# A change to a kernel

A Trainium2 kernel in Tile. Each change is traced through the code before it is run; then its result is given, and at the end why.

## The inputs

From the reference program:

~~~python
D_MODEL = 1024
BATCH = 1
SEQ = 2048
DEPTH = 1
HEAD_DIM = 64
N_HEADS = D_MODEL // HEAD_DIM
N_SB_HEADS = N_HEADS // 2
N_CA_HEADS = N_HEADS - N_SB_HEADS
D_SB = N_SB_HEADS * HEAD_DIM
D_CA = N_CA_HEADS * HEAD_DIM
D_IN = 3 * D_SB + 3 * D_CA
D_FF = 4 * D_MODEL
CHUNK = 64
LEFT_CHUNKS = 8
BAND = (LEFT_CHUNKS + 1) * CHUNK
REL_CLIP = 128
N_REL = 2 * REL_CLIP + 1
Q_BLOCK = 128
EPS = 1e-6
NEG_INF = -1e30
kernel_name = "hybrid_stickbreak_chunkrel_adaln_encoder"
_drawn_inputs = setup_inputs
def setup_inputs(seed: int = 0) -> dict:
    key = jax.random.key(seed)
    ks = jax.random.split(key, 16)
    f32 = jnp.float32
    x = jax.random.normal(ks[0], (BATCH, SEQ, D_MODEL), f32)
    c = jax.random.normal(ks[1], (BATCH, D_MODEL), f32)
    g_norm1 = 1.0 + 0.01 * jax.random.normal(ks[2], (DEPTH, D_MODEL), f32)
    w_in = jax.random.normal(ks[3], (DEPTH, D_MODEL, D_IN), f32) * D_MODEL ** -0.5
    g_q = 1.0 + 0.01 * jax.random.normal(ks[4], (DEPTH, HEAD_DIM), f32)
    g_k = 1.0 + 0.01 * jax.random.normal(ks[5], (DEPTH, HEAD_DIM), f32)
    rel_bias = 0.1 * jax.random.normal(ks[6], (DEPTH, N_CA_HEADS, N_REL), f32)
    w_o = jax.random.normal(ks[7], (DEPTH, D_MODEL, D_MODEL), f32) * D_MODEL ** -0.5
    g_norm2 = 1.0 + 0.01 * jax.random.normal(ks[8], (DEPTH, D_MODEL), f32)
    w1 = jax.random.normal(ks[9], (DEPTH, D_MODEL, D_FF), f32) * D_MODEL ** -0.5
    w2 = jax.random.normal(ks[10], (DEPTH, D_FF, D_MODEL), f32) * D_FF ** -0.5
    w_ada = jax.random.normal(ks[11], (DEPTH, D_MODEL, 6 * D_MODEL), f32) * (0.5 * D_MODEL ** -0.5)
    b_ada = 0.01 * jax.random.normal(ks[12], (DEPTH, 6 * D_MODEL), f32)
    return {"x": x, "c": c, "g_norm1": g_norm1, "w_in": w_in, "g_q": g_q, "g_k": g_k,
            "rel_bias": rel_bias, "w_o": w_o, "g_norm2": g_norm2, "w1": w1, "w2": w2,
            "w_ada": w_ada, "b_ada": b_ada}
def setup_inputs(seed=0):
    import zlib
    import numpy as np
    out = dict(_drawn_inputs(seed))
    spreads = {}
    factors = {'g_norm1': 8.0, 'g_q': 8.0, 'g_k': 8.0, 'rel_bias': 8.0, 'g_norm2': 8.0, 'b_ada': 3.443}
    for name, (base, spread) in spreads.items():
        noise = np.random.default_rng([zlib.crc32(name.encode()), seed]).standard_normal(out[name].shape)
        drawn = base * np.exp(spread * noise) if base else spread * noise
        out[name] = __import__('jax').numpy.asarray(drawn.astype(out[name].dtype))
    for name, factor in factors.items():
        out[name] = (out[name] * factor).astype(out[name].dtype)
    return out
~~~

## The kernel

This version passes the check below. Parts that the changes do not touch are left out, as marked.

~~~python
from contextlib import ExitStack
from itertools import product
import concourse.bass as bass
import concourse.tile as tile
from concourse import mybir
from concourse.masks import make_identity
from concourse._compat import with_exitstack
F32 = mybir.dt.float32
F32R = mybir.dt.float32r
BF16 = mybir.dt.bfloat16
AF = mybir.ActivationFunctionType
ALU = mybir.AluOpType
AX = mybir.AxisListType
PSUM = bass.MemoryType.PSUM
DRAM = bass.MemoryType.DRAM
P = 128
S = 2048
D = 1024
HD = 64
NH = 8
DFF = 4096
KT = D // P
TB = 512
NTB = S // TB
CW = 256
# ... lines 26 to 33 left out
class Banks:
    def __init__(self, *homes):
        self.homes = list(homes)
    def tile(self, shape, dtype, tag, name):
        pl, tag, bufs = self.homes.pop(0)
        self.homes.append((pl, tag, bufs))
        return pl.tile(shape, dtype, tag=tag, name=name, bufs=bufs)
class Later:
    def __init__(self):
        self.jobs = []
    def add(self, ticks, job):
        self.jobs.append([ticks, job])
    def tick(self):
        for j in self.jobs:
            j[0] -= 1
        now = [j for j in self.jobs if j[0] <= 0]
        self.jobs = [j for j in self.jobs if j[0] > 0]
        for j in now:
            j[1]()
    def flush(self):
        while self.jobs:
            self.jobs.pop(0)[1]()
@with_exitstack
def encoder_kernel(ctx, tc, xT, c, g1, g2, w_in, w_rest, gqk, bias, w_o, w1, w2, w_ada, b_ada, out):
    nc = tc.nc
    act, dve, pool, sp = nc.scalar, nc.vector, nc.gpsimd, nc.sync
    pe = Ordered(tc, nc.tensor)
    osp = Ordered(tc, nc.sync)
    WIN = 640
    cpool = ctx.enter_context(tc.tile_pool(name="cpool", bufs=1))
    dram = ctx.enter_context(tc.tile_pool(name="dram", bufs=1, space=DRAM))
    rp = ctx.enter_context(tc.tile_pool(name="rp", bufs=2))
    rows = {}
    ring = ctx.enter_context(tc.tile_pool(name="ring", bufs=3))
    padr = ctx.enter_context(tc.tile_pool(name="padr", bufs=1, side="right"))
    padr.tile([P, 56], F32, tag="pad", name="padr")
    pz = ctx.enter_context(tc.tile_pool(name="pz", bufs=4, space=PSUM))
    zb, db = (pz, "z", 4), (pz, "ps", 2)
    dense = Banks(db)
    hx = ctx.enter_context(ExitStack())
    hxp = hx.enter_context(tc.tile_pool(name="hxp", bufs=KT))
    def scratch(name, shape, *counts):
        return {i: dram.tile(shape, F32, name=name + "_".join(map(str, i))) for i in product(*map(range, counts))}
    scr_q = scratch("scr_q", [P, 2, TB], 2, NTB, NH // 2)
    scr_k = scratch("scr_k", [2, P, TB], 2, NTB, NH // 2)
    scr_v = scratch("scr_v", [NH // 2, P, TB // P, 2 * HD], 2, NTB, 2)
    scr_m = scratch("scr_m", [P, 2, TB], NTB, KT)
    scr_x = scratch("scr_x", [P, TB], NTB, KT)
# ... lines 82 to 88 stand in the diff
    vcol = cpool.tile([P, 2, NH // 2, 4 * NTB], F32, name="vcol")[:, 0]
    pool.memset(vcol, 0.0)
    ones = cpool.tile([P, P], F32, name="ones")
    pool.memset(ones, 1.0)
    zero = cpool.tile([P, 1], F32, name="zero")
    pool.memset(zero, 0.0)
    mhalf = cpool.tile([P, 2 * NH], F32, name="mhalf")
    pool.memset(mhalf, -0.5)
    gcol = cpool.tile([P, 2, KT], F32, name="gcol")
    gqk_sb = cpool.tile([P, 2], F32, name="gqk_sb")
    gqk_s = cpool.tile([P, 2], F32, name="gqk_s")
    bcol = cpool.tile([P, 6 * KT], F32, name="bcol")
    mod = cpool.tile([P, 6 * KT], F32, name="mod")
    aff = cpool.tile([P, 2, KT], F32, name="aff")
    cols = cpool.tile([P, 184], F32, name="cols")
    pool.memset(cols, 0.0)
    small = {t: [cols[:, 8 * (4 * i + j) : 8 * (4 * i + j) + 1] for j in range(4)] for i, t in enumerate(("m0", "m1", "l", "r"))}
    def column(tag):
        small[tag].append(small[tag].pop(0))
        return small[tag][-1]
    later = Later()
    def split(hi, lo, src, lo_eng=None):
        act.copy(hi, src)
        (lo_eng or dve).tensor_tensor(lo, src, hi.bitcast(F32), op=ALU.subtract)
    def rsqrt(y, v, t):
        n = v.shape[-1]
        pool.tensor_tensor(y, v, mhalf[:, :n], op=ALU.pow)
        pool.tensor_tensor(t, y, y, op=ALU.mult)
        pool.tensor_tensor(t, t, v, op=ALU.mult)
        pool.tensor_scalar(t, t, -0.5, 1.5, op0=ALU.mult, op1=ALU.add)
        pool.tensor_tensor(y, y, t, op=ALU.mult)
    def norm_sums(pl, src, tg, eng=None):
        acc = pl.tile([P, TB], F32, tag="nsa", name=f"nsa{tg}")
        for k in range(KT):
            x = src(k)
# ... lines 124 to 131 left out
        pv = pp.tile([P, TB], F32, tag="ps", name=f"pv{tg}")
# ... lines 133 to 139 left out
        if meanwhile:
            meanwhile()
        dg = pl.tile([P, 4, P], F32, tag="ndg", name=f"ndg{tg}", bufs=1)
        dve.tensor_tensor(
            dg, ident.unsqueeze(1).to_broadcast([P, 4, P]), y.unsqueeze(2).to_broadcast([P, 4, P]), op=ALU.mult
        )
        return dg
    def norm_spread(pp, dg, tg):
        pr = pp.tile([P, TB], F32, tag="ps", name=f"pr{tg}")
        for i in range(4):
            pe.matmul(pr[:, i * P : (i + 1) * P], ones, dg[:, i, :], start=True, stop=True)
        return pr
    def norm_apply(which, x, k, dst, pl, tg):
        j = 3 * which * KT + k
        a, b = aff[:, which, k : k + 1], mod[:, j : j + 1]
        hi, lo = dst[k][:, 0, :], dst[k][:, 1, :]
        act.activation(x, x, AF.Identity, scale=a, bias=b)
        split(hi, lo, x)
    def mm3(ps, st_hi, st_lo, mv_hi, mv_lo, first, last, more=False):
        pe.matmul(ps, st_hi, mv_hi, start=first, stop=False, skip_group_check=more)
        pe.matmul(ps, st_hi, mv_lo, start=False, stop=False, skip_group_check=more)
        pe.matmul(ps, st_lo, mv_hi, start=False, stop=last, skip_group_check=more)
    def store_qk(kind, ca, ps, st, pair, tb, g=None):
        if g is None:
            split(st[:, 0, :], st[:, 1, :], ps)
        else:
            act.activation(st[:, 0, :], ps, AF.Copy, scale=g)
            dve.scalar_tensor_tensor(st[:, 1, :], ps, g, st[:, 0, :].bitcast(F32), op0=ALU.mult, op1=ALU.subtract)
        at = (ca, tb, pair)
        sp.dma_start(scr_k[at].rearrange("l d t -> d l t") if kind else scr_q[at], st.bitcast(F32))
    def store_v(ca, ps, pl, hf, tb, t2, nm):
        sv = pl.tile([P, 4, 2, 2, HD], F32R, tag="st", name=f"sv{nm}")
        split(sv[:, :, :, 0, :], sv[:, :, :, 1, :], ps.rearrange("p (t h d) -> p h t d", t=2, d=HD))
        sp.dma_start(
# ... lines 174 to 188 stand in the diff
        dve.scalar_tensor_tensor(xr, ps, mod[:, 2 * KT + n : 2 * KT + n + 1], xr, op0=ALU.mult, op1=ALU.add)
        stores.append(lambda: sp.dma_start(scr_x[g, n], xr))
    def load_residual(g, n, pl):
        xr = temp(f"xr{g}_{n}") if drain else pl.tile([P, TB], F32, tag="xr", name=f"xr{g}_{n}")
        sp.dma_start(xr, xT[n * P : (n + 1) * P, g * TB : (g + 1) * TB])
        return xr
    CAQK, VALS = (6, 8), (4, 10)
    WT = 9
    pa, er = ctx.enter_context(ExitStack()), ctx.enter_context(ExitStack())
    if True:
        xp = er.enter_context(tc.tile_pool(name="xp", bufs=KT + 2, side="right"))
        adaw = er.enter_context(tc.tile_pool(name="adaw", bufs=4, side="right"))
        hp = er.enter_context(tc.tile_pool(name="hp", bufs=1, side="right"))
        np_ = pa.enter_context(tc.tile_pool(name="np_", bufs=2))
        padn = pa.enter_context(tc.tile_pool(name="padn", bufs=1))
        padn.tile([P, 32], F32, tag="pad", name="padn")
        stp = pa.enter_context(tc.tile_pool(name="stp", bufs=6))
        wp = pa.enter_context(tc.tile_pool(name="wp", bufs=WT))
        ppc = er.enter_context(tc.tile_pool(name="ppC", bufs=1, space=PSUM))
        pp, pq = Banks(zb), Banks(db)
        cb = stp.tile([P, D], F32, tag="bg", name="cb", bufs=2)
        cg = stp.tile([P, D], F32, tag="bg", name="cg", bufs=2)
        cs = ppc.tile([P, D], F32, name="cs")
        def ada_column(j, wa):
            m = mod[:, j : j + 1]
            dve.tensor_tensor_reduce(wa, wa, cs, 1.0, bcol[:, j : j + 1], ALU.mult, ALU.add, m)
        behind = Later()
        norms = Later()
        def ada(j):
            wa = adaw.tile([P, D], F32, tag="wa", name=f"wa{j}")
            sp.dma_start(wa, w_ada[j * P : (j + 1) * P, :])
            behind.add(4, lambda: ada_column(j, wa))
        def affine(which):
            sc = mod[:, (3 * which + 1) * KT : (3 * which + 2) * KT]
            dve.scalar_tensor_tensor(aff[:, which, :], sc, 1.0, gcol[:, which, :], op0=ALU.add, op1=ALU.mult)
        raws, wts, free = {}, {}, [WT]
        def load_raw(key, m, q=None):
            p = key[1]
            if p < 4:
                raws[key, 0] = ring.tile([P, KT, CW], F32, tag="r8", name=f"wr{key[0]}_{p}")
                src = w_in[p]
            else:
                raws[key, m] = ring.tile([P, KT // 2, TB], F32, tag="r8", name=f"wr{key[0]}_{p}_{m}")
                src = w_rest[p // 2 - 2][:, m * KT // 2 : (m + 1) * KT // 2, :]
            (q or sp).dma_start(raws[key, m], src)
# ... lines 234 to 236 left out
        def four(w):
            return w.rearrange("p a (b c) -> p a b c", c=CW)
        def weight_parts(key, m):
            f, p = key
            w = w_tile(f"{f}_{p}_{m}")
            wts.setdefault(key, []).append(w)
            if p < 4:
                src = raws[key, 0][:, 2 * m : 2 * m + 2, :]
                hi, lo = (four(w)[:, :, l, :] for l in range(2))
            else:
                src = raws[key, m // 4][:, m % 4, :]
                hi, lo = w[:, 0, :], w[:, 1, :]
            split(hi, lo, src)
            if f == 2 and p > 1:
                behind.add(1, lambda: act.dma_start(scr_w[p,][:, 2 * m : 2 * m + 2], four(w).bitcast(F32)))
            if f == 0 and p in VALS:
                for c in range(2):
                    behind.add(
                        2 + m // 4,
                        lambda c=c: sp.dma_start(
                            scr_w[p + c,][:, m, :, :], w[:, :, c * CW : (c + 1) * CW].bitcast(F32)
# ... lines 258 to 264 left out
        def pump():
            while coming and free[0]:
                weight_parts(*coming.pop(0))
        scales = []
        def scale_last():
            for x in scales:
                x[0] += 1
            while scales and scales[0][0] == 2:
                scales.pop(0)[1]()
        def stage(nm):
            return stp.tile([P, 2, TB], F32R, tag="st", name=f"st{nm}")
        def project(key, tb, ht, last):
            f, piece = key
            nm = f"{f}_{piece}_{tb}"
            if piece < 4:
                kind, hf = divmod(piece, 2)
                for n in range(2):
                    ps = pp.tile([P, TB], F32, tag="ps", name=f"pq{nm}_{n}")
                    cl = slice(n * P, (n + 1) * P)
# ... lines 284 to 292 left out
                    store_qk(kind, 0, ps, stage(f"{nm}_{n}"), hf * 2 + n, tb)
# ... lines 294 to 296 left out
            qh = []
            for tt in range(4):
                ps = pp.tile([P, TB], F32, tag="ps", name=f"pt{nm}_{tt}")
                tl = slice(tt * P, (tt + 1) * P)
                if last and tt == 3:
                    pump()
                for k in range(KT):
                    mm3(ps, ht[k][:, 0, tl], ht[k][:, 1, tl], *weight_of(key, k), k == 0, k == KT - 1)
                    if last and tt == 3:
# ... lines 306 to 308 left out
                if kind == 2 and not ca:
                    step_values(tb, tt, ps, nm)
                    yield
                    continue
                if kind == 2:
                    if tt % 2 == 0:
                        svs = [
                            stp.tile([P, NH // 2, 2, 2, HD], F32R, tag="st", name=f"sv{nm}_{tt}_{hf}") for hf in range(2)
                        ]
                    for hf, sv in enumerate(svs):
                        half = ps[:, hf * CW : (hf + 1) * CW].rearrange("p (h d) -> p h d", d=HD)
                        split(sv[:, :, tt % 2, 0, :], sv[:, :, tt % 2, 1, :], half)
                        if tt % 2:
                            sp.dma_start(
                                scr_v[ca, tb, hf][:, :, tt - 1 : tt + 1, :].rearrange("h p t e -> p h (t e)"),
                                sv.rearrange("p h t l d -> p h (t l d)").bitcast(F32),
                            )
                    yield
                    continue
                sq = np_.tile([P, TB], F32, tag="nsq", name=f"csq{nm}_{tt}")
                act.activation(sq, ps, AF.Square)
                v = np_.tile([P, NH], F32, tag="cv", name=f"cv{nm}_{tt}")
                dve.tensor_reduce(v, sq.rearrange("p (h d) -> p h d", d=HD), axis=AX.X, op=ALU.add)
                dve.tensor_scalar(v, v, 1.0 / HD, EPS, op0=ALU.mult, op1=ALU.add)
                y = np_.tile([P, NH], F32, tag="cy", name=f"cy{nm}_{tt}")
                t = np_.tile([P, NH], F32, tag="ct", name=f"ct{nm}_{tt}")
                rsqrt(y, v, t)
                def scale(tt=tt, ps=ps, y=y):
                    q = stp.tile([P, TB], F32, tag="qh", name=f"qh{nm}_{tt}", bufs=6)
                    qh.append(q)
                    dve.tensor_tensor(
                        q.rearrange("p (h d) -> p h d", d=HD), ps.rearrange("p (h d) -> p h d", d=HD),
                        y.unsqueeze(2).to_broadcast([P, NH, HD]), op=ALU.mult,
                    )
                scales.append([0, scale])
                if tt == 3:
                    def turn(n):
                        pt = pq.tile([P, TB], F32, tag="ps", name=f"px{nm}_{n}")
                        for i in range(4):
                            pe.transpose(pt[:, i * P : (i + 1) * P], qh[i][:, n * P : (n + 1) * P], ident)
                        store_qk(kind, 1, pt, stage(f"{nm}_{n}"), n, tb, gqk_s[:, kind : kind + 1])
# ... lines 350 to 373 stand in the diff
                        stp.tile([P, NH // 2, 2, 2, HD], F32R, tag="st", name=f"sv{nm}_{t}_{hf}") for hf in range(2)
                    ]
                for hf, sv in enumerate(halves):
                    half = nx[:, hf * CW : (hf + 1) * CW].rearrange("p (h d) -> p h d", d=HD)
# ... lines 378 to 388 stand in the diff
            def rest():
                hi, lo = (stp.tile([P, KT, P], F32R, tag="st", name=f"wo{x}{n}") for x in "hl")
                split(hi, lo, raw)
                for l, w in enumerate((hi, lo)):
                    sp.dma_start(scr_wo[n,][:, l, :, :], w.bitcast(F32))
            behind.add(4, rest)
        def prepare_bias(h):
            b = stp.tile([P, WIN], F32, tag="bg", name=f"b{h}", bufs=2)
            sp.dma_start(b, bias[h])
            def rest():
                pool.memset(b[0:HD, WIN - HD :], NEG)
                pool.memset(b[HD:P, 0:HD], NEG)
                sp.dma_start(scr_b[h,], b)
            behind.add(4, rest)
        xts, hts = {}, {}
        jobs = [(0, 3, 3), (0, 6, 3), (0, 6, 2), (2, 3, 2), (2, 2, 2), (0, 8, 3), (0, 8, 2), (2, 0, 2), (2, 1, 2)]
        jobs += [(0, p, t) for p in (4, 10) for t in (3, 2)]
        jobs += [(1, p, t) for p, t in ((6, 1), (6, 0), (8, 1), (8, 0), (4, 1))]
        keys = list(dict.fromkeys((f, p) for f, p, _ in jobs))
        loads = [(key, m) for key in keys for m in range(1 if key[1] < 4 else 2)]
        count = {key: 4 if key[1] < 4 else KT for key in keys}
        def load_raws(*q):
            while loads and len(raws) - sum(len(wts.get(k, ())) >= (4 if k[1] < 4 else 4 * m + 4) for k, m in raws) < 3:
                load_raw(*loads.pop(0), *q)
        def load_x(tb, q=None):
            xts[tb] = []
            for k in range(KT):
                xt = xp.tile([P, TB], F32, tag="xt", name=f"xt{tb}_{k}")
                (q or sp).dma_start(xt, xT[k * P : (k + 1) * P, tb * TB : (tb + 1) * TB])
                xts[tb].append(xt)
        def start_norm(tb, wait, more):
            tg = f"a{tb}"
            acc = norm_sums(np_, lambda k: xts[tb][k], tg)
            def second():
# ... lines 423 to 429 left out
        def end_norm(tb, ht):
            hts[tb] = ht
            for k, x in enumerate(xts[tb]):
                b = mod[:, k : k + 1]
                act.activation(ht[k][:, 0, :], x, AF.Identity, bias=b)
                dve.scalar_tensor_tensor(
                    ht[k][:, 1, :], x, b, ht[k][:, 0, :].bitcast(F32), op0=ALU.add, op1=ALU.subtract
# ... lines 437 to 440 left out
                return [hxp.tile([P, 2, TB], F32R, tag="hx", name=f"ht{tb}_{k}") for k in range(KT)]
# ... lines 442 to 445 left out
        load_x(3, osp)
        osp.dma_start(cb, c.partition_broadcast(P))
        osp.dma_start(bcol, b_ada)
        osp.dma_start(gcol[:, 0, :], g1)
        first = (2, 0, 1)
        wraw, adas = [], {}
        def load_first(k):
            if k % 2 == 0:
                wraw.append(ring.tile([P, 2, 3, CW], F32, tag="r8", name=f"wf{k}"))
            osp.dma_start(wraw[-1][:, k % 2], w_in[0:3, :, k, :].rearrange("g p c -> p g c"))
            for j in (KT + k, k):
                adas[j] = adaw.tile([P, D], F32, tag="wa", name=f"wa{j}")
                osp.dma_start(adas[j], w_ada[j * P : (j + 1) * P, :])
# ... lines 459 to 475 left out
        wide = hp.tile([P, KT, 2, 2, CW], F32R, tag="hp", name="wide")
        w2s = [four(w_tile(f"first_{m}")) for m in range(4)]
        pss = [b.tile([P, TB], F32, tag="ps", name=f"pq{p}_3_{n}") for b, (p, n) in zip((pp, pp, pq) * 2, product(first, range(2)))]
# ... lines 479 to 489 left out
            first_x(k)
        for k in range(KT):
            if k + 2 < KT:
                load_first(k + 2)
            if k + 1 < KT:
                for j in (KT + k + 1, k + 1):
                    ada_column(j, adas[j])
                first_scale(k + 1)
            if k:
                norm_apply(0, xts[3][k], k, hts[3], np_, "a3")
            if k + 2 < KT:
                first_w(k + 2)
            if k + 4 < KT:
                first_x(k + 4)
            if k == KT - 3:
                load_raw(*loads.pop(0), osp)
                load_x(2, osp)
            if k == KT - 1:
                for m in range(4):
                    weight_parts((0, 3), m)
            for m, p in enumerate(first):
                hi, lo = [w2s[k // 2][:, k % 2, l] if p == 2 else wide[:, k, l, p] for l in range(2)]
                for n in range(2):
                    cl = slice(n * P, (n + 1) * P)
                    mm3(
                        pss[2 * m + n], hi[:, cl], lo[:, cl], hts[3][k][:, 0, :], hts[3][k][:, 1, :],
                        k == 0, k == KT - 1,
                    )
        free[0] += 4
        sp = osp
        load_raws()
        for m, p in enumerate(first):
            for n in range(2):
                grp, hf = divmod(p, 2)
# ... lines 524 to 530 stand in the diff
            todo.insert(6 * i + 5, (4.4, lambda i=i: prepare_wo(i)))
        credit = 0.0
        start_norm(2, 2, 2)
        def hook(job, n):
            if (job, n) == ((0, 3, 3), 1):
                dve.tensor_scalar_mul(gqk_s[:, 0:1], gqk_sb[:, 0:1], 0.125)
                dve.tensor_copy(gqk_s[:, 1:2], gqk_sb[:, 1:2])
                for p in range(2):
                    sp.dma_start(scr_w[p,], wide[:, :, :, p, :].bitcast(F32))
            if (job, n) == ((0, 6, 3), 2):
                norms.flush()
                end_norm(2, h_tile(2))
            if (job, n) == ((0, 6, 2), 1):
                load_x(1)
            if (job, n) == ((0, 4, 3), 0):
                start_norm(1, 5, 3)
            if (job, n) == ((0, 10, 2), 0):
                norms.flush()
                end_norm(1, h_tile(1))
                load_x(0)
                behind.add(2, lambda: start_norm(0, 3, 2))
            if (job, n) == ((1, 6, 1), 2):
                norms.flush()
                end_norm(0, h_tile(0))
            if (job, n) == ((1, 6, 0), 1):
                sp.dma_start(scr_h, whole[0].bitcast(F32))
        def run_job(n):
            nonlocal credit
            key, t = jobs[n][:2], jobs[n][2]
            last = n + 1 == len(jobs) or jobs[n + 1][:2] != key
            load_raws()
            if last and key != keys[-1]:
                after = keys[keys.index(key) + 1]
                coming.extend((after, m) for m in range(len(wts.get(after, ())), count[after]))
            bank = project(key, t, hts[t], last)
            for b in range(2 if key[1] < 4 else 4):
                hook(jobs[n], b)
                next(bank)
                behind.tick()
                norms.tick()
                later.tick()
                credit += (2.4 if key[0] else 1.65) if key[1] > 3 else 1.0 * key[0]
                while todo and credit > 0:
                    cost, job = todo.pop(0)
# ... lines 575 to 581 left out
        for _, job in todo:
            job()
        todo.clear()
        behind.flush()
# ... lines 586 to 588 left out
    if True:
        kp0 = ph.enter_context(tc.tile_pool(name="kp0", bufs=3, side="right"))
# ... lines 591 to 594 left out
        ldq = osp
        sp = nc.sync
        held = kp0.tile([P, TB], F32, tag="held", name="held", bufs=1)
# ... lines 598 to 602 left out
        def load_q(ca, h, g):
            q = kp0.tile([P, 2, TB], F32R, tag="q", name=f"q{ca}_{h}_{g}")
            r = (h % 2) * HD
            for dup in range(2):
                ldq.dma_start(q[dup * HD : (dup + 1) * HD, :, :].bitcast(F32), scr_q[ca, g, h // 2][r : r + HD])
            return q
        def load_k(ca, h, tb, n, nm):
            k = (kp1 if ca else kp0).tile([P, n * TB], F32R, tag=f"k{ca}", name=f"k{ca}_{h}_{nm}")
            r = (h % 2) * HD
            for i in range(n):
                for l in range(2):
                    ldq.dma_start(
                        k[l * HD : (l + 1) * HD, i * TB : (i + 1) * TB].bitcast(F32),
                        scr_k[ca, tb + i, h // 2][l, r : r + HD],
                    )
            return k
        def load_v(ca, h, tb, n, nm):
            v = (kp1 if ca else kp0).tile([P, n * TB // P, 2 * HD], F32R, tag=f"v{ca}", name=f"v{ca}_{h}_{nm}", bufs=3 if ca == 0 else 2)
            for i in range(n):
                ldq.dma_start(
                    v[:, i * 4 : i * 4 + 4].bitcast(F32),
                    scr_v[ca, tb + i, h // 4][h % 4],
                )
            return v
        def finish(u):
            r = (u.h % 2) * HD
            q = HD - r
# ... lines 630 to 632 left out
            act.copy(tmp[r : r + HD, :], u.acc[q : q + HD, :])
            act.copy(o[r : r + HD, :], u.acc[r : r + HD, :])
            if u.h % 2:
                soon.append(lambda: total(u, o, tmp))
        def total(u, o, tmp):
            pool.tensor_tensor(o, o, tmp, op=ALU.add)
            if not u.ca:
                c = vcol[:, u.h // 2, 4 * u.g : 4 * u.g + 4].unsqueeze(2).to_broadcast([P, 4, P])
                o4 = o.rearrange("p (t c) -> p t c", c=P)
                pool.tensor_tensor(o4, o4, c, op=ALU.add)
            soon.append(lambda: keep(u, o))
        def keep(u, o):
# ... lines 645 to 648 left out
            if u.ca and u.h == NH - 1 and u.g > 0:
                filler.append(Filler(outproj, u.g))
        pend = {}
        class Unit:
# ... lines 653 to 664 left out
            def parts(self, j):
# ... lines 666 to 670 left out
                cols = slice(q0 * P, q1 * P)
                split(wh[:, cols], wl[:, cols], wt[:, cols])
                self.wt[j] = (wh, wl, cols, kb)
            def values(self, j):
# ... lines 675 to 677 left out
                wh, wl, cols, kb = self.wt.pop(j)
                end = self.last and j == len(self.blocks) - 1
                pe.matmul(self.acc[:, cols], self.v[:, kb, :], wh[:, cols], start=self.first and j == 0, stop=False)
                pe.matmul(self.acc[:, cols], self.v[:, kb, :], wl[:, cols], start=False, stop=end)
                if end:
                    soon.append(lambda: finish(self))
        class SB(Unit):
            ca = 0
            def __init__(self, h, g, c):
                self.c = c
                super().__init__(h, g, c == g, c == NTB - 1)
# ... lines 689 to 699 left out
            def load_values(self):
                if self.c == 0:
                    assert {(0, hf, j) for hf in range(2) for j in range(2)} <= stepped
                self.v = load_v(0, self.h, self.c, 1, f"{self.g}_{self.c}")
            def scores(self, qi):
# ... lines 705 to 708 left out
                qs = slice(qi * P, (qi + 1) * P)
                pe.matmul(z[:, :n], self.q[:, 0, qs], self.k[:, c0:], start=True, stop=False)
                pe.matmul(z[:, :n], self.q[:, 1, qs], self.k[:, c0:], start=False, stop=True)
            def soft1(self, qi):
# ... lines 713 to 725 left out
                self.ws.append((pt, c0))
# ... lines 727 to 731 left out
        class CA(Unit):
            ca = 1
            def __init__(self, h, g):
                super().__init__(h, g, True, True)
                self.weight = 0.9 * (1 if g < NTB - 1 else 0.55)
                self.nk = min(2 * TB, S - g * TB)
# ... lines 738 to 750 left out
            def scores(self, qi):
                nm = f"{self.nm}_{qi}"
                n, hn = self.size(qi)
                if qi == 0 and n > hn:
                    self.tails = pz.tile([P, TB], F32, tag="z", name=f"ct{nm}")
                    for i in range(STEPS):
                        t = self.tails[:, i * P : (i + 1) * P]
                        ks = slice(i * P + TB, i * P + WIN)
# ... lines 759 to 761 left out
                ks = slice(qi * P, qi * P + hn)
# ... lines 763 to 774 left out
            def soft1(self, qi):
# ... lines 776 to 780 left out
                self.s, m = self.sm.pop(qi)
# ... lines 782 to 787 left out
            def soft2(self, qi):
# ... lines 789 to 794 left out
                self.ws.append(e)
# ... lines 796 to 798 left out
                first.append(scale)
# ... lines 800 to 804 left out
        class Filler:
            def __init__(self, make, *x):
                self.tiles = []
                self.gen = make(self, *x)
                self.src = next(self.gen)
            def fetch(self, n):
                while len(self.tiles) < n:
                    pl = (hx2, hxp, hxp)[turn[0] % 3]
                    turn[0] += 1
                    for k in range(len(self.tiles), len(self.tiles) + KT // 2):
                        t = pl.tile([P, 2, TB], F32R, tag="hx", name=f"fx{turn[0]}_{k}")
                        sp.dma_start(t.bitcast(F32), self.src(k))
                        self.tiles.append(t)
            def ahead(self):
                if self.src:
                    self.fetch(KT // 2)
            def moving(self):
                if self.src:
                    self.fetch(KT)
                return self.tiles
        def fill_qkv(self, tb, ht, pieces):
# ... lines 826 to 828 left out
            def load(piece, i):
                w = ring.tile([P, KT // 2, 2, CW], F32R, tag="r8", name=f"fw{tb}_{piece}_{i}")
# ... lines 831 to 834 left out
            for n, piece in enumerate(pieces):
                grp, hf = divmod(piece, 2)
                w, nxt = nxt, []
                for j in range(2):
                    if n == len(pieces) - 1 and j:
                        yield "ahead"
                    nm = f"f{tb}_{piece}_{j}"
                    ps = dense.tile([P, TB], F32, tag="ps", name=f"p{nm}")
                    last = 0 if grp < 2 else 1
                    for tt in range(last + 1):
                        tl = slice((2 * j + tt) * P, (2 * j + tt + 1) * P)
                        for k in range(KT):
                            if n + 1 < len(pieces) and j and tt == last and k in (0, 4):
                                nxt.append(load(pieces[n + 1], k // 4))
                            wk = w[k // 4][:, k % 4]
                            for i, (a, b) in enumerate(((0, 0), (0, 1), (1, 0))):
                                flags = {"start": k == 0 and i == 0, "stop": k == KT - 1 and i == 2}
                                if grp < 2:
                                    pe.matmul(ps, wk[:, a, j * P : (j + 1) * P], ht[k][:, b, :], **flags)
                                    yield 1.0
                                else:
                                    pe.matmul(ps[:, tt * CW : (tt + 1) * CW], ht[k][:, b, tl], wk[:, a, :], **flags)
                                    yield 0.5
                    def keep():
                        if grp < 2:
                            st = fp.tile([P, 2, TB], F32R, tag="st", name=f"st{nm}")
                            store_qk(grp, 0, ps, st, hf * 2 + j, tb)
                        elif grp == 2:
                            late_values(tb, hf, j, ps, nm)
                        else:
                            store_v(grp // 3, ps, fp, hf, tb, j, nm)
                        if j:
                            have.add((piece, tb))
                    yield keep
# ... lines 869 to 892 stand in the diff
            def load(n):
                w = ring.tile([P, 2, KT, P], F32R, tag="r8", name=f"ow{g}_{n}")
                sp.dma_start(w.bitcast(F32), scr_wo[n,])
                return w
            mx = self.moving()
            ws = [load(0), load(1)]
            rx = load_residual(g, 0, xrp)
            yield "wait"
            for n in range(KT):
                w, xr = ws.pop(0), rx
                if g == 1:
                    resident[n] = w
                if n + 2 < KT:
                    ws.append(load(n + 2))
                if n + 1 < KT:
                    rx = load_residual(g, n + 1, xrp)
                else:
                    yield "ahead"
                ps = dense.tile([P, TB], F32, tag="ps", name=f"po{g}_{n}")
                for k in range(KT):
                    for i, (l, m) in enumerate(((0, 0), (0, 1), (1, 0))):
                        pe.matmul(
                            ps, w[:, l, k, :], mx[k][:, m, :], start=k == 0 and i == 0, stop=k == KT - 1 and i == 2
                        )
                        yield 1.0
                yield lambda n=n, ps=ps, xr=xr: finish_row(g, n, ps, xr)
        def finish_row(g, n, ps, xr):
            residual(g, n, ps, xr)
            if g < 2 and drain:
                return
            stores.pop()()
            if g < 2:
                return
            def square():
                sq = rows[g] if n == 0 else op.tile([P, TB], F32, tag="otmp", name=f"sq{g}_{n}")
                act.activation(sq, xr, AF.Square)
                if n:
                    soon.append(lambda: add(sq))
            def add(sq):
                pool.tensor_tensor(rows[g], rows[g], sq, op=ALU.add)
                if n == KT - 1:
                    later.add(3, second)
            def second():
                dg = norm_rstd(op, dense, rows[g], f"m{g}")
                later.add(5, lambda: third(dg))
            def third(dg):
                pr = dense.tile([P, TB], F32, tag="ps", name=f"prm{g}")
                for i in range(4):
                    pe.matmul(pr[:, i * P : (i + 1) * P], ones, dg[:, i, :], start=True, stop=True)
                later.add(1, lambda: dve.tensor_copy(rows[g], pr))
            if n == 0:
                rows[g] = rp.tile([P, TB], F32, tag="r", name=f"r{g}")
            soon.append(square)
# ... lines 946 to 950 left out
        for g in range(NTB - 1, -1, -1):
            units += [SB(h, g, c) for h in range(NH) for c in range(g, NTB)]
            units += [CA(h, g) for h in range(NH)]
# ... lines 954 to 960 left out
        def fill(part):
# ... lines 962 to 965 left out
            while credit >= 1 and filler and not rest:
                got = next(filler[0].gen, None)
                if got is None:
                    filler.pop(0)
                elif got == "ahead":
                    for f in filler[1:2]:
                        f.ahead()
                elif callable(got):
                    soon.append(got)
                    rest = 1
                elif got in RESTS:
# ... lines 977 to 1002 left out
        behind.flush()
        later.flush()
        pa.close()
        hx2 = hx.enter_context(tc.tile_pool(name="hx2", bufs=KT // 2))
        xrp = hx.enter_context(tc.tile_pool(name="xrp", bufs=3))
# ... lines 1008 to 1011 left out
        fp = ph.enter_context(tc.tile_pool(name="fp", bufs=3))
# ... lines 1013 to 1015 left out
        for i in range(len(steps) + LAG):
# ... lines 1017 to 1034 left out
            while first:
                first.pop(0)()
            for j in js:
                back.parts(j)
                late.append((back, j))
# ... lines 1040 to 1043 left out
            while len(late) > AVLAG:
                value(*late.pop(0))
# ... lines 1046 to 1049 left out
            later.tick()
        for u, j in late:
            value(u, j)
        while soon:
            soon.pop(0)()
        later.flush()
    sp = osp
    drain.append(True)
# ... lines 1058 to 1064 left out
    if True:
# ... lines 1066 to 1072 left out
        def operand(src, nm, eng=None, dst=None):
            o = opp.tile([P, 2, TB], F32R, tag="op", name=f"op{nm}") if dst is None else dst
            split(o[:, 0, :], o[:, 1, :], src, eng)
            return o
        homes = [ring, ring, spare, ring]
        def raw_pair(shape, dtype, name):
            homes.append(homes.pop(0))
            return homes[-1].tile(shape, dtype, tag="r8", name=name)
# ... lines 1081 to 1088 left out
            return pp.tile([P, TB], F32, tag="ps", name=f"ps{nm}")
        steps, jobs = [], {}
        def at(n, job):
            jobs.setdefault(n, []).append(job)
        hops = {}
        def norm2(tb, step):
# ... lines 1095 to 1099 left out
            def add(k):
                x = xs.pop(k)
                act.activation(x if k else acc, x, AF.Square)
                if k:
                    dve.tensor_tensor(acc, acc, x, op=ALU.add)
            def second():
                dg = norm_rstd(np2, pp, acc, f"m{tb}")
                def third():
                    pr = bank(f"r{tb}")
                    for i in range(4):
                        pe.matmul(pr[:, i * P : (i + 1) * P], ones, dg[:, i, :], start=True, stop=True)
                    dve.tensor_copy(acc, pr)
                    rows[tb] = acc
                later.add(2, third)
# ... lines 1114 to 1116 left out
            at(step + KT + 4, lambda: later.add(2, second))
        def right_blocks(mb, k, home):
# ... lines 1119 to 1127 left out
            def low(i, nm):
                dve.tensor_tensor(hops[i, k][:, 1, :], y[nm], hops[i, k][:, 0, :].bitcast(F32), op=ALU.subtract)
            def less(nm, a, b):
                column_sum(dve, y[nm], y[a], y[b], ALU.subtract)
# ... lines 1132 to 1140 left out
            def mixed():
                low(1, "11")
                low(3, "22")
                less("11", "12", "11")
                high(5, "11")
                low(2, "21")
                less("12", "22", "12")
                high(7, "12")
            def rest():
                low(5, "11")
                less("22", "22", "11")
                high(6, "22")
                low(7, "12")
                less("21", "21", "22")
# ... lines 1155 to 1164 left out
        class First(Step):
            pair = {}
# ... lines 1167 to 1170 left out
            def prepare(self, home=None):
# ... lines 1172 to 1174 left out
                src = {1: d["11"], 2: d["12"], 4: d["22"]}.get(i)
                self.w = operand(d["S", i] if src is None else src, f"w{self.nm}", dst=home)
            def load(self):
                d, j = First.pair.setdefault((self.mb, self.j), {}), self.j
# ... lines 1179 to 1189 left out
            def sums(self, d):
# ... lines 1191 to 1196 left out
                column_sum(pool, s2, s1, d["11"], ALU.subtract)
                column_sum(pool, s3, d["11"], d["21"], ALU.subtract)
                column_sum(pool, s4, d["12"], s2, ALU.subtract)
                d["S", 5], d["S", 6], d["S", 7], d["S", 3] = s1, s2, s3, s4
            def run(self):
                d, i, nm = First.pair[self.mb, self.j], self.i, self.nm
# ... lines 1203 to 1206 left out
                for k in range(HK):
                    ks = slice(k * P, (k + 1) * P)
# ... lines 1209 to 1225 left out
                if i == 3:
                    c12 = self.hidden(column_sum(dve, d["v"], ps, d["v"], ALU.add))
                    def rest():
                        t1 = column_sum(dve, kept(f"a{nm}"), c12, d["c11"], ALU.subtract)
                        self.keep(5, t1)
                        d["t2"] = column_sum(dve, kept(f"b{nm}"), d["c22"], t1, ALU.subtract)
                        self.keep(6, d["t2"])
                        self.keep(7, column_sum(dve, c12, d["c22"], c12, ALU.subtract))
                    later.add(2, rest)
                if i == 4:
                    c21 = self.hidden(column_sum(dve, d["u"], ps, d["u"], ALU.add), 2)
                    def end():
                        self.keep(4, column_sum(dve, kept(f"e{nm}"), c21, d["t2"], ALU.subtract))
                        del First.pair[self.mb, self.j]
                    later.add(2, end)
# ... lines 1241 to 1246 left out
            def keep(self, i, src):
                sp.dma_start(scr_hid[self.mb, i, self.j // 2][:, self.j % 2, :], src)
        def second_sums(j, step):
            t = []
            def load():
                t.append(raw_pair([P, 2, 2, TB], F32, f"w2s_{j}"))
# ... lines 1253 to 1259 left out
            sums = ((5, "22", "21", "22", ALU.add), (7, "21", "11", "21", ALU.subtract))
            sums += ((6, "11", "22", "11", ALU.subtract), (3, "12", "12", "11", ALU.subtract))
            for n, x in enumerate(sums):
                at(step + n + (0 if j else 4), lambda x=x: out(*x))
        class Second(Step):
            tiles = frees = 2
            banks, raws, whole = {}, {}, {}
            def __init__(self, mb, i, j):
                self.mb, self.i, self.j, self.nm = mb, i, j, f"{mb}_{i}_{j}"
            def load(self):
# ... lines 1270 to 1279 left out
                Second.raws[mb, i, j // 2] = h, w
            def prepare(self):
                mb, i, j = self.mb, self.i, self.j
                h, w = Second.raws[mb, i, j // 2]
                self.h = operand(h[:, j % 2, :], f"h{self.nm}")
                self.w = operand(w[:, j % 2, :], f"v{self.nm}")
            def run(self):
# ... lines 1287 to 1294 left out
                for n in range(HK):
                    ns = slice(n * P, (n + 1) * P)
# ... lines 1297 to 1332 left out
        class Mixed(Step):
            parts = {}
# ... lines 1335 to 1338 left out
            def fetch(self, *ks):
                for k in range(*ks):
                    m = Mixed.parts[k] = opp.tile([P, 2, TB], F32R, tag="op", name=f"opm{self.g}_{k}")
                    sp.dma_start(m.bitcast(F32), scr_m[self.g, k])
            def load(self):
                g, n = self.g, self.n
                self.w = resident.pop(n, None)
                if self.w is None:
                    self.w = ring.tile([P, 2, KT, P], F32R, tag="r8", name=f"wo{g}_{n}")
                    sp.dma_start(self.w.bitcast(F32), scr_wo[n,])
            def load_row(self):
                g, n = self.g, self.n
                self.xr = kept(f"xr{g}_{n}")
                sp.dma_start(self.xr, xT[n * P : (n + 1) * P, g * TB : (g + 1) * TB])
            def run(self):
# ... lines 1354 to 1356 left out
                for k in range(KT):
                    m = Mixed.parts[k]
                    mm3(ps, w[:, 0, k, :], w[:, 1, k, :], m[:, 0, :], m[:, 1, :], k == 0, k == KT - 1)
                self.then()
                residual(g, n, ps, self.xr)
                later.add(2, stores.pop())
# ... lines 1363 to 1395 left out
        left = filler.pop(0)
        def row():
            while force(left) is False:
                pass
            while len(stores) > 2:
                stores.pop(0)()
# ... lines 1402 to 1415 left out
        while stores:
            stores.pop(0)()
# ... lines 1418 to 1430 left out
        for n, s in enumerate(steps):
# ... lines 1432 to 1439 left out
                firsts = spare.tile([P, 2, 2, TB], F32R, tag="r8", name="opr")
# ... lines 1441 to 1446 left out
            later.tick()
def _lay_out(i):
# ... lines 1449 to 1451 left out
    return {
# ... lines 1453 to 1456 left out
        "w_in": i["w_in"][0][:, : 4 * CW].reshape(KT, P, 4, CW).transpose(2, 1, 0, 3),
        "w_rest": i["w_in"][0][:, 4 * CW :].reshape(KT, P, 4, TB).transpose(2, 1, 0, 3),
# ... lines 1459 to 1466 left out
def kernel(**inputs):
# ... lines 1468 to 1476 left out
    out = nc.dram_tensor("out_0_dram", (D, S), F32, kind="ExternalOutput").ap()
# ... lines 1478 to 1482 left out
~~~

## The check

Each version is built for the chip and then run in the instruction-level simulator with its race detector on. The run must end, and the outputs must be finite and agree with the reference within bounds. A version can fail by a data race, a semaphore race, a deadlock, NaN or inf, wrong values, a read of memory that it has not written, or a refusal by the build. The simulator fills memory that was never written with NaN and refuses most reads of bytes that still belong to an earlier tile. Tile gives a tile its slot at its first write; tiles of one tag take their slots in the order in which the code first writes them, while other ready work may be reordered; a deadlock over slots is found when the kernel is built.

## Change 1, to the kernel above

~~~diff
--- before.py
+++ after.py
@@ -82,7 +82,7 @@
     scr_w = scratch("scr_w", [P, KT, 2, CW], 12)
     scr_wo = scratch("scr_wo", [P, 2, KT, P], KT)
     scr_b = scratch("scr_b", [P, WIN], NH)
-    scr_r = dram.tile([S + P, NH * HD], F32, name="scr_r")
+    scr_f = dram.tile([4 * NTB + 1, NH * HD, 1], F32, name="scr_f")
     scr_h = dram.tile([P, KT, 2, TB], F32, name="scr_h")
     ident = cpool.tile([P, P], F32, name="ident")
     make_identity(nc, ident)
@@ -174,15 +174,17 @@
             scr_v[ca, tb, hf][:, :, 2 * t2 : 2 * t2 + 2, :].rearrange("h p t e -> p h (t e)"),
             sv.rearrange("p h t l d -> p h (t l d)").bitcast(F32),
         )
-    def raw_rows(tb, t, n, cols):
-        r = tb * TB + t * P
-        return scr_r[r : r + n * P, cols].rearrange("(t p) e -> p t e", p=P)
-    def next_rows(tb, t, n, cols):
-        r = tb * TB + t * P + 1
-        return scr_r[r : r + n * P, cols].rearrange("(t p) e -> p t e", p=P)
+    def step_down(nx, raw):
+        act.dma_start(nx[0 : P - 1], raw[1:P])
+    def step_over(nx, raw):
+        act.dma_start(nx[P - 1 : P], raw[0:1])
+    def next_block(tb, cols):
+        return scr_f[4 * tb + 4 : 4 * tb + 5, cols, :].rearrange("i p o -> i (p o)")
+    def first_row(tb, t, cols):
+        return scr_f[4 * tb + t : 4 * tb + t + 1, cols, :].rearrange("i p o -> i (p o)")
     def first_values(tb, pairs):
         for pr in pairs:
-            src = scr_r[tb * TB : (tb + 1) * TB, pr * P : (pr + 1) * P].rearrange("(i r) p -> p i r", r=P)[:, :, 0:1]
+            src = scr_f[4 * tb : 4 * tb + 4, pr * P : (pr + 1) * P, :].rearrange("i p o -> p i o")
             sp.dma_start(vcol[:, pr, 4 * tb : 4 * tb + 4].unsqueeze(2), src)
     stores, drain = [], []
     def residual(g, n, ps, xr):
@@ -350,24 +352,31 @@
                     for n in range(4):
                         later.add(3 + n // 2, lambda n=n: turn(n))
                 yield
-        waiting, halves = [], []
+        before, halves = {}, []
         def step_values(tb, tt, ps, nm):
             raw = stp.tile([P, TB], F32, tag="qh", name=f"vr{nm}_{tt}", bufs=6)
+            if tb > 1:
+                nx = stp.tile([P, TB], F32, tag="qh", name=f"vn{nm}_{tt}", bufs=6)
+            elif tt % 2:
+                nx = before["pair"][:, 1]
+            else:
+                before["pair"] = stp.tile([P, 2, TB], F32, tag="bg", name=f"vn{nm}_{tt}", bufs=2)
+                nx = before["pair"][:, 0]
             act.copy(raw, ps)
-            sp.dma_start(raw_rows(tb, tt, 1, slice(None))[:, 0], raw)
-            waiting.append((tt, raw))
-            for n in range(1 if tt < 3 else 2):
-                if waiting[0][0] == tt and tt < 3:
-                    break
-                t, r = waiting.pop(0)
-                behind.add(2 + n, lambda t=t, r=r: follow(tb, t, r, nm))
+            step_down(nx, raw)
+            act.dma_start(first_row(tb, tt, slice(None)), raw[0:1])
+            if tt:
+                step_over(before[tt - 1][1], raw)
+            before[tt] = raw, nx
+            if tt:
+                behind.add(1, lambda: follow(tt - 1, nm))
             if tt == 3:
-                behind.add(2, lambda: first_values(tb, range(NH // 2)))
-        def follow(tb, t, raw, nm):
-            nx = stp.tile([P, TB], F32, tag="qh", name=f"vn{nm}_{t}", bufs=6)
-            sp.dma_start(nx, next_rows(tb, t, 1, slice(None))[:, 0])
-            def less():
-                pool.tensor_tensor(nx, nx, raw, op=ALU.subtract)
+                act.dma_start(nx[P - 1 : P], next_block(tb, slice(None)))
+                behind.add(1, lambda: follow(tt, nm))
+                behind.add(4, lambda: first_values(tb, range(NH // 2)))
+        def follow(t, nm):
+            raw, nx = before[t]
+            pool.tensor_tensor(nx, nx, raw, op=ALU.subtract)
             def parts():
                 if t % 2 == 0:
                     halves[:] = [
@@ -378,11 +387,10 @@
                     split(sv[:, :, t % 2, 0, :], sv[:, :, t % 2, 1, :], half)
                     if t % 2:
                         sp.dma_start(
-                            scr_v[0, tb, hf][:, :, t - 1 : t + 1, :].rearrange("h p t e -> p h (t e)"),
+                            scr_v[0, int(nm[-1]), hf][:, :, t - 1 : t + 1, :].rearrange("h p t e -> p h (t e)"),
                             sv.rearrange("p h t l d -> p h (t l d)").bitcast(F32),
                         )
-            behind.add(1, less)
-            behind.add(2, parts)
+            behind.add(1, parts)
         def prepare_wo(n):
             raw = stp.tile([P, KT, P], F32, tag="bg", name=f"wo{n}", bufs=2)
             sp.dma_start(raw, w_o[n])
@@ -524,7 +532,7 @@
                 store_qk(grp, 0, pss[2 * m + n], stage(f"f{p}_3_{n}"), hf * 2 + n, 3)
         osp.dma_start(gcol[:, 1, :], g2)
         osp.dma_start(gqk_sb, gqk)
-        osp.dma_start(scr_r[S, :].rearrange("(p f) -> p f", p=P), vcol[:, 0, : NH * HD // P])
+        osp.dma_start(scr_f[4 * NTB].rearrange("(p f) o -> p (f o)", p=P), vcol[:, 0, : NH * HD // P])
         todo = [(1.5, lambda j=j: ada(j)) for j in range(2 * KT, 6 * KT)]
         for i in range(NH):
             todo.insert(6 * i + 2, (1.8, lambda i=i: prepare_bias(i)))
@@ -869,24 +877,28 @@
         raws = {}
         def late_values(tb, hf, j, ps, nm):
             cols = slice(hf * CW, (hf + 1) * CW)
-            raw = raws[j] = fp.tile([P, 2, CW], F32, tag="vr", name=f"vr{nm}", bufs=2)
+            raw = fp.tile([P, 2, CW], F32, tag="vr", name=f"vr{nm}", bufs=2)
+            nx = xrp.tile([P, 2, CW], F32, tag="xr", name=f"vn{nm}")
             act.copy(raw, ps.rearrange("p (t c) -> p t c", t=2))
-            sp.dma_start(raw_rows(tb, 2 * j, 2, cols), raw)
+            step_down(nx, raw)
+            step_over(nx[:, 0], raw[:, 1])
+            for t in range(2):
+                act.dma_start(first_row(tb, 2 * j + t, cols), raw[0:1, t])
+            if j:
+                step_over(raws[0][1][:, 1], raw[:, 0])
+                act.dma_start(nx[P - 1 : P, 1], next_block(tb, cols))
+            raws[j] = raw, nx
             if not j:
                 return
             for i in range(2):
-                later.add(1 + i, lambda i=i, raw=raws[i]: late_follow(tb, hf, i, raw, nm))
-            later.add(2, lambda: first_values(tb, (2 * hf, 2 * hf + 1)))
-        def late_follow(tb, hf, j, raw, nm):
-            nx = xrp.tile([P, 2, CW], F32, tag="xr", name=f"vn{nm}_{j}")
-            sp.dma_start(nx, next_rows(tb, 2 * j, 2, slice(hf * CW, (hf + 1) * CW)))
-            def less():
-                pool.tensor_tensor(nx, nx, raw, op=ALU.subtract)
+                later.add(2 + i, lambda i=i, r=raws[i]: late_follow(tb, hf, i, *r, nm))
+            later.add(6, lambda: first_values(tb, (2 * hf, 2 * hf + 1)))
+        def late_follow(tb, hf, j, raw, nx, nm):
+            pool.tensor_tensor(nx, nx, raw, op=ALU.subtract)
             def parts():
                 store_v(0, nx.rearrange("p t c -> p (t c)"), fp, hf, tb, j, f"{nm}_{j}")
                 stepped.add((tb, hf, j))
-            later.add(1, less)
-            later.add(2, parts)
+            later.add(1, parts)
         stepped = set()
         def outproj(self, g):
             yield lambda k: scr_m[g, k]
~~~

### Trace

1. Hunks in order.
 - The DRAM tile `scr_r` [2176, 512] becomes `scr_f` [17, 512, 1], the first row of each 128-row block plus one end row.
 - `raw_rows` and `next_rows` go. `step_down`, `step_over`, `next_block` and `first_row` come, all `act.dma_start` or DRAM views. `first_values` reads `scr_f`.
 - `step_values` takes `nx` from "qh" (6 slots) for `tb > 1`, else from half a "bg" tile (2 slots). `follow` loses its load.
 - `parts` takes its block from `int(nm[-1])`, at delay 1.
 - The zero row is written into `scr_f[16]`.
 - `late_values` takes `nx` from "xr" (3 slots) when `raw` is made. The delays become 2+i, 1 and 6.

2. Do the shapes agree? `step_down` copies [127, 512] to [127, 512], or [127, 2, 256] in the late form. `raw[0:1]` is [1, 512], and `first_row` gives "i (p o)" = [1, 512]. In the late form `raw[0:1, t]` and `scr_f[.., cols, :]` are both [1, 256]. `scr_f[4 * NTB]` is [512, 1], and with p=128 it becomes [128, 4] against `vcol[:, 0, :4]`. `first_values` moves [128, 4, 1] to [128, 4, 1]. All are plain same-dtype DMAs between SBUF and DRAM or SBUF and SBUF, with partitions in dim 0. The Trainium skill's DMA page lets ACT issue such copies; it reserves casts and accumulation for GpSimd. Shapes and engine are legal.

3. Is every byte of `nx` written before `pool.tensor_tensor(nx, nx, raw, ...)`?
 - Early form, tt=0: `step_down` fills rows 0..126. At tt=1, `step_over(before[0][1], raw)` fills row 127, and only then is `follow(0)` added. tt=1 and 2 go the same way.
 - tt=3: `act.dma_start(nx[P - 1 : P], next_block(tb, ...))` comes before `follow(3)`.
 - Late form, j=0: `step_over(nx[:, 0], raw[:, 1])` gives row 127 of block 0. At j=1, `step_over(raws[0][1][:, 1], raw[:, 0])` gives row 127 of block 1, then `next_block` gives j=1's last row. The follows are added after that.
 Every row is covered, and each row 127 holds the next block's first row.

4. Who writes the `next_block` row? tb=3 reads row 16, written by the `osp` zero store while `vcol` still holds its memset. tb=2 reads row 12, written by `first_row(3, 0)`. tb=1 reads row 8, written by job (0,4,2). tb=0 reads row 4, written by job (1,4,1) across all columns. The job list runs (0,4,3), (0,4,2), (1,4,1), and the late phase follows. A DMA reading DRAM that another DMA wrote needs a semaphore wait, as the Trainium skill's DMA page warns. `scr_f` is one tile from the `dram` pool, and writer precedes reader in code, so Tile emits that wait.

5. Do the Python closures reach the right objects? `run_job` calls `next(bank)` and then `behind.tick()`, so an added delay of 1 runs in the same trip. tt=1: follow(0). tt=2: parts(0), follow(1). tt=3: parts(1), follow(2), follow(3). The next job's first tick runs parts(2), parts(3). `follow` reads `before[t]` before the next job overwrites it, and `parts` keeps its own `nx`. `halves` is replaced at t=0 and t=2 only, each after the previous pair is stored. `nm` is `f"{f}_{piece}_{tb}"`, so `int(nm[-1])` is tb. The names are right.

6. Can the "qh" slots lock for tb=3 and 2? First writes run raw0, nx0, raw1, nx1, raw2, nx2, raw3, nx3. raw3 needs raw0's slot; raw0's last reader is follow(0), coded at tt=1. nx3 needs nx0's slot, whose last reader is parts(0) at tt=2. In job (0,4,2), raw0 and nx0 need raw1 and nx1, finished by parts(1) at tt=3. raw1 and nx1 need raw2 and nx2, and parts(2) came at the previous tick. Each release is coded ahead of its claimant.

7. tb=1 is harder: (1,8,0) leaves four "qh" tiles for `turn`. `later.add(3 + n // 2, ...)` puts turn(0), turn(1) at the tick of tt=1 and turn(2), turn(3) at the tick of tt=2. raw0 and raw1 take the other two slots. raw2, coded at tt=2, needs a slot that turn(3) still reads, and turn(3) is coded after it. Does a cycle form? nx1's row 127 waits for raw2, so parts(1) waits too, and it holds the two "st" tiles that parts(0) opened. "st" order is turn0, turn1, sv, sv, turn2, turn3. With 6 slots, two pinned `sv` tiles leave four for the turns. The transposes are ordered ahead of tt=3's matmuls on PE and do not need raw2. The evacuation of turn(0) and turn(1), coded at the tick of tt=1, is ahead of the copy into raw2. The wait ends with no cycle.

8. Can "bg" lock for tb=1? pair0 is claimed at tt=0 and pair1 at tt=2, while parts(1), pair0's last reader, comes at tt=3. One other "bg" claimant between them would matter. By the printed costs, todo sums to 32×1.5 + 8×1.8 + 8×4.4 = 97.6, and its last entry, `prepare_wo(7)`, starts once 93.2 is spent. Credit before (1,6,1) is 4×6.6 + 16 + 26.4 = 68.8. The 16 trips before (1,4,1) add 38.4, giving 107.2, and 93.2 is passed at the third trip of (1,8,1). Its `rest` follows 4 ticks later, inside (1,8,0). Lines 575 to 581, which spend the credit, are left out. On the printed costs both slots are free and the two pairs sit side by side. Size: [P, 2, 512] fp32 is 4096 bytes, equal to [P, D].

9. "xr" in the late phase: nx0 and nx1 of one half use two of three slots. The next half's nx0 takes the third, and its nx1 needs an old one, released by parts a few ticks after j=1; 96 matmuls lie between halves' second keeps. A following `outproj` claims residual tiles after them in tag order. If it waits, it waits on nx tiles whose readers are pool, act and dve work that needs none of the residual tiles. "vr" with 2 slots turns over likewise: raw0's last reader is late_follow(0). No lock is seen.

10. Do DMAs and in-place subtraction collide? `step_down` writes rows 0..126 and `step_over` row 127, disjoint. pair[:, 0] and pair[:, 1] are disjoint free ranges. `raw` is read by several DMAs and pool with no writer until its release. Tile orders DMA completion against the subtraction through tile accesses; ACT issue order is not relied on.

11. Is the delayed `first_values` late for its reader? In the early form a delay of 4, or `behind.flush()`, keeps it within the first phase. In the late form it comes 6 ticks after j=1, while `stepped` fills at ticks 3 and 4. `total` reads `vcol` for g=0 only after a head has run c=0..3 and at an odd h. The first c=0 load asserts all `stepped` entries. The four blocks of two heads take more than the two or three ticks left, so the write is coded first.

12. Nothing followed reaches a failure. The riskiest access is the tb=1 chain, raw2 into row 127 of nx1 while `sv` tiles are pinned; the 6 "st" slots and `stage(f"{nm}_{n}")` ordering close it. What remains open is the hidden credit loop beside the two "bg" slots and any hidden use of the removed names. The forecast is a pass, with a slot deadlock as the main residual risk.

Verdict before the run: it passes the check (chance of passing: 77 in 100).

### Result

The version passed the check.

## Why change 1 passed

A near version deadlocked:

~~~text
DeadlockException: Deadlock detected!
Tile fx2_4_7073 (needed by I-7074, InstDMACopy from kernel.py::817) is waiting for a slot of tag 'hx' of pool 'hxp' (bufs=8); all of that tag's slots are held by ht1_0_2690, ht1_1_2691, ht1_2_2692, ht1_3_2693, ht1_4_2694, ht1_5_2695, ht1_6_2696, ht1_7_2697.
Tile vr1_4_1_1_3902 (needed by I-3904, InstTensorCopy from kernel.py::33) is waiting for a slot of tag 'qh' of pool 'stp' (bufs=6); all of that tag's slots are held by qh1_8_0_0_3708, qh1_8_0_1_3795, qh1_8_0_2_3868, qh1_8_0_3_3900, vn1_4_1_0_3871, vr1_4_1_0_3870.
[cut]
~~~

From that version to this one:

~~~diff
--- before.py
+++ after.py
@@ -355,5 +355,12 @@
         before, halves = {}, []
         def step_values(tb, tt, ps, nm):
-            raw, nx = (stp.tile([P, TB], F32, tag="qh", name=f"v{x}{nm}_{tt}", bufs=6) for x in "rn")
+            raw = stp.tile([P, TB], F32, tag="qh", name=f"vr{nm}_{tt}", bufs=6)
+            if tb > 1:
+                nx = stp.tile([P, TB], F32, tag="qh", name=f"vn{nm}_{tt}", bufs=6)
+            elif tt % 2:
+                nx = before["pair"][:, 1]
+            else:
+                before["pair"] = stp.tile([P, 2, TB], F32, tag="bg", name=f"vn{nm}_{tt}", bufs=2)
+                nx = before["pair"][:, 0]
             act.copy(raw, ps)
             step_down(nx, raw)
~~~

The tightest place is `step_values` for tb=1, right after job (1,8,0). Its four "qh" tiles stay held until turn(3), coded at the tick of tt=2. Two of the six slots remain.

The deciding rule, from the statement of Tile under "The check", is that Tile gives a tile its slot at its first write.

In the near version raw and nx of tt=0 both took "qh". The message shows exactly that: `qh1_8_0_0` to `qh1_8_0_3`, `vn1_4_1_0` and `vr1_4_1_0` hold the tag while `vr1_4_1_1` waits. The code supplies the likely rest. `step_over(before[tt - 1][1], raw)` makes nx0 wait for raw1, so follow(0) and parts(0) wait. The message is cut; the `hxp` wait is likely downstream.

Here `nx = before["pair"][:, 0]` lies in "bg", so raw0 and raw1 take the two free slots. follow(0), raw0's last reader, proceeds and frees a slot that raw2 can take; parts(0) and the turns proceed too. For tb 3 and 2 no turns are pending, so `if tb > 1` may keep nx in "qh".

On a chip. No chip run of this version is shown, and a pass in the simulator leaves that open.

The trace in hindsight. Step 7 decided it: "raw0 and raw1 take the other two slots". The step tests only raw2 and does not say that the first pair of sv tiles depends on raw1. A sentence of step 7 is false: raw2 does not need a slot that turn(3) still reads, because raw0's last reader is follow(0), coded at the tick of tt=1, so raw2 can take raw0's slot. The step's conclusion that no cycle forms still holds. Recounted: todo 97.6, credit 68.8 and 107.2, 93.2 passed at the third trip of (1,8,1), 96 matmuls per half; all agree. Step 8 rested on the left-out lines that spend the credit, and step 9's absence of a lock was partly judged. The pass settles both for this build and simulator. Use of the removed names in left-out lines is settled too.

To carry over. When a tile newly depends on the next trip's tile, as row 127 of nx does on the next raw, count the slots free until both exist. Then follow tag order, and the order kept on each `Ordered` engine, through the other pools to whatever releases the held slots.
